# Re-spaced SBUF layout and interleaved token columns for the output projection

A Trainium2 kernel in raw Bass, reviewed for correctness before it was run.

## The reference

~~~python
import math
import jax, jax.numpy as jnp
from jax import lax
import numpy as np
D_MODEL = 2048
BATCH = 1
SEQ = 512
DEPTH = 1
A_HEADS = 8
A_HEAD_DIM = 64
A_V_DIM = 2 * A_HEAD_DIM
A_WIDTH = A_HEADS * A_V_DIM
B_HEADS = 8
B_Q_LORA = 512
B_KV_LORA = 512
B_NOPE = 128
B_ROPE = 64
B_V_DIM = 128
B_WIDTH = B_HEADS * B_V_DIM
N_BRANCH = 2
ROPE_THETA = 10000.0
NORM_EPS = 1e-6
SUBLN_EPS = 1e-5
Q_BLOCK = 128
A_Q_COLS = A_HEADS * 2 * A_HEAD_DIM
A_K_COLS = A_HEADS * 2 * A_HEAD_DIM
A_V_COLS = A_WIDTH
A_G_COLS = A_WIDTH
B_CQ_COLS = B_Q_LORA
B_CKV_COLS = B_KV_LORA
B_KR_COLS = B_ROPE
B_G_COLS = B_WIDTH
MERGE_COLS = N_BRANCH * D_MODEL
_SIZES = [A_Q_COLS, A_K_COLS, A_V_COLS, A_G_COLS, B_CQ_COLS, B_CKV_COLS, B_KR_COLS, B_G_COLS, MERGE_COLS]
IN_COLS = sum(_SIZES)
SPLIT_POINTS = [int(v) for v in np.cumsum(_SIZES)[:-1]]
kernel_name = "hybrid_diffattn_mla_gated_encoder"
def _rmsnorm(x, g, eps=NORM_EPS):
    xf = x.astype(jnp.float32)
    y = xf * lax.rsqrt(jnp.mean(xf * xf, axis=-1, keepdims=True) + eps)
    return y.astype(x.dtype) * g
def _lambda_init(layer_idx):
    return 0.8 - 0.6 * math.exp(-0.3 * layer_idx)
def _alibi_slopes(n_heads):
    return jnp.asarray([2.0 ** (-8.0 * (h + 1) / n_heads) for h in range(n_heads)], dtype=jnp.float32)
def _rope_cos_sin(pos):
    half = B_ROPE // 2
    inv = ROPE_THETA ** (-jnp.arange(half, dtype=jnp.float32) / half)
    ang = pos.astype(jnp.float32)[..., None] * inv
    return jnp.cos(ang), jnp.sin(ang)
def _apply_rope(t, cos, sin):
    half = t.shape[-1] // 2
    t1 = t[..., :half].astype(jnp.float32)
    t2 = t[..., half:].astype(jnp.float32)
    out = jnp.concatenate([t1 * cos - t2 * sin, t1 * sin + t2 * cos], axis=-1)
    return out.astype(t.dtype)
def _to_blocks(t):
    b, s = t.shape[0], t.shape[1]
    nb = s // Q_BLOCK
    return t.reshape(b, nb, Q_BLOCK, *t.shape[2:]).swapaxes(0, 1)
def _from_blocks(t):
    nb, b = t.shape[0], t.shape[1]
    return t.swapaxes(0, 1).reshape(b, nb * Q_BLOCK, *t.shape[3:])
def _diff_attention(q1, q2, k1, k2, v, pos_f, lam, slopes):
    scale = A_HEAD_DIM ** -0.5
    def one_block(args):
        qb1, qb2, pb = args
        dist = jnp.abs(pb[:, :, None] - pos_f[:, None, :])
        bias = -slopes[None, :, None, None] * dist[:, None]
        s1 = jnp.einsum('bqhd,bkhd->bhqk', qb1, k1).astype(jnp.float32) * scale + bias
        s2 = jnp.einsum('bqhd,bkhd->bhqk', qb2, k2).astype(jnp.float32) * scale + bias
        p = jax.nn.softmax(s1, axis=-1) - lam * jax.nn.softmax(s2, axis=-1)
        return jnp.einsum('bhqk,bkhe->bqhe', p.astype(v.dtype), v)
    out = lax.map(one_block, (_to_blocks(q1), _to_blocks(q2), _to_blocks(pos_f)))
    return _from_blocks(out)
def _mla_attention(q_nope, q_rope, k_nope, k_rope, v):
    scale = (B_NOPE + B_ROPE) ** -0.5
    def one_block(args):
        qn, qr = args
        s = (jnp.einsum('bqhd,bkhd->bhqk', qn, k_nope)
             + jnp.einsum('bqhr,bkr->bhqk', qr, k_rope)).astype(jnp.float32) * scale
        p = jax.nn.softmax(s, axis=-1)
        return jnp.einsum('bhqk,bkhe->bqhe', p.astype(v.dtype), v)
    out = lax.map(one_block, (_to_blocks(q_nope), _to_blocks(q_rope)))
    return _from_blocks(out)
def setup_inputs(seed: int = 0) -> dict:
    key = jax.random.key(seed)
    ks = jax.random.split(key, 20)
    f32 = jnp.float32
    nrm = lambda k, shape, fan_in: jax.random.normal(k, shape, f32) * (fan_in ** -0.5)
    gain = lambda k, shape: 1.0 + 0.02 * jax.random.normal(k, shape, f32)
    x = jax.random.normal(ks[0], (BATCH, SEQ, D_MODEL), f32)
    offsets = jax.random.randint(ks[1], (BATCH, 1), 0, 1024, dtype=jnp.int32)
    positions = (jnp.arange(SEQ, dtype=jnp.int32)[None, :] + offsets).astype(jnp.int32)
    return {
        "x": x,
        "positions": positions,
        "norm_g": gain(ks[2], (DEPTH, D_MODEL)),
        "w_in": nrm(ks[3], (DEPTH, D_MODEL, IN_COLS), D_MODEL),
        "lam_q1": 0.1 * jax.random.normal(ks[4], (DEPTH, A_HEAD_DIM), f32),
        "lam_k1": 0.1 * jax.random.normal(ks[5], (DEPTH, A_HEAD_DIM), f32),
        "lam_q2": 0.1 * jax.random.normal(ks[6], (DEPTH, A_HEAD_DIM), f32),
        "lam_k2": 0.1 * jax.random.normal(ks[7], (DEPTH, A_HEAD_DIM), f32),
        "a_subln_g": gain(ks[8], (DEPTH, A_V_DIM)),
        "w_oa": nrm(ks[9], (DEPTH, A_WIDTH, D_MODEL), A_WIDTH),
        "q_norm_g": gain(ks[10], (DEPTH, B_Q_LORA)),
        "w_uq": nrm(ks[11], (DEPTH, B_Q_LORA, B_HEADS * (B_NOPE + B_ROPE)), B_Q_LORA),
        "kv_norm_g": gain(ks[12], (DEPTH, B_KV_LORA)),
        "w_ukv": nrm(ks[13], (DEPTH, B_KV_LORA, B_HEADS * (B_NOPE + B_V_DIM)), B_KV_LORA),
        "w_ob": nrm(ks[14], (DEPTH, B_WIDTH, D_MODEL), B_WIDTH),
        "w_out": nrm(ks[15], (DEPTH, D_MODEL, D_MODEL), D_MODEL),
        "final_g": gain(ks[16], (D_MODEL,)),
    }
def reference(x, positions, norm_g, w_in, lam_q1, lam_k1, lam_q2, lam_k2, a_subln_g, w_oa,
              q_norm_g, w_uq, kv_norm_g, w_ukv, w_ob, w_out, final_g):
    b, s, _ = x.shape
    pos_f = positions.astype(jnp.float32)
    slopes = _alibi_slopes(A_HEADS)
    cos, sin = _rope_cos_sin(positions)
    for layer in range(DEPTH):
        lam_init = _lambda_init(layer)
        h = _rmsnorm(x, norm_g[layer])
        proj = h @ w_in[layer]
        aq, ak, av, ag, cq, ckv, kr, bg, mg = jnp.split(proj, SPLIT_POINTS, axis=-1)
        aq = aq.reshape(b, s, A_HEADS, 2, A_HEAD_DIM)
        ak = ak.reshape(b, s, A_HEADS, 2, A_HEAD_DIM)
        av = av.reshape(b, s, A_HEADS, A_V_DIM)
        lam = (jnp.exp(jnp.sum(lam_q1[layer].astype(jnp.float32) * lam_k1[layer].astype(jnp.float32)))
               - jnp.exp(jnp.sum(lam_q2[layer].astype(jnp.float32) * lam_k2[layer].astype(jnp.float32)))
               + lam_init)
        oa = _diff_attention(aq[..., 0, :], aq[..., 1, :], ak[..., 0, :], ak[..., 1, :], av,
                             pos_f, lam, slopes)
        oa = _rmsnorm(oa, a_subln_g[layer], SUBLN_EPS) * (1.0 - lam_init)
        ya = (oa.reshape(b, s, A_WIDTH) * jax.nn.silu(ag)) @ w_oa[layer]
        q = (_rmsnorm(cq, q_norm_g[layer]) @ w_uq[layer]).reshape(b, s, B_HEADS, B_NOPE + B_ROPE)
        kv = (_rmsnorm(ckv, kv_norm_g[layer]) @ w_ukv[layer]).reshape(b, s, B_HEADS, B_NOPE + B_V_DIM)
        q_nope, q_rope = q[..., :B_NOPE], q[..., B_NOPE:]
        k_nope, vb = kv[..., :B_NOPE], kv[..., B_NOPE:]
        q_rope = _apply_rope(q_rope, cos[:, :, None, :], sin[:, :, None, :])
        k_rope = _apply_rope(kr, cos, sin)
        ob = _mla_attention(q_nope, q_rope, k_nope, k_rope, vb)
        yb = (ob.reshape(b, s, B_WIDTH) * jax.nn.silu(bg)) @ w_ob[layer]
        ga, gb = jnp.split(mg, 2, axis=-1)
        merged = jax.nn.sigmoid(ga) * ya + jax.nn.sigmoid(gb) * yb
        x = x + merged @ w_out[layer]
    return _rmsnorm(x, final_g)
_drawn_inputs = setup_inputs
def setup_inputs(seed=0):
    import zlib
    import numpy as np
    out = dict(_drawn_inputs(seed))
    spreads = {}
    factors = {'norm_g': 5.261,
     'lam_k1': 6.959,
     'lam_q2': 7.335,
     'lam_k2': 2.81,
     'a_subln_g': 8.0,
     'q_norm_g': 8.0,
     'kv_norm_g': 8.0,
     'final_g': 2.904}
    for name, (base, spread) in spreads.items():
        noise = np.random.default_rng([zlib.crc32(name.encode()), seed]).standard_normal(out[name].shape)
        drawn = base * np.exp(spread * noise) if base else spread * noise
        out[name] = __import__('jax').numpy.asarray(drawn.astype(out[name].dtype))
    for name, factor in factors.items():
        out[name] = (out[name] * factor).astype(out[name].dtype)
    return out
~~~

## The kernel before

This version passed the check below.

Parts that the change does not touch are left out, as marked.

~~~python
import math
from collections import namedtuple
from contextlib import ExitStack
import concourse.bass as bass
from concourse import mybir
F32 = mybir.dt.float32
F32R = mybir.dt.float32r
I32 = mybir.dt.int32
ALU = mybir.AluOpType
ACT = mybir.ActivationFunctionType
AX_X = mybir.AxisListType.X
P = 128
SEQ, D_MODEL = 512, 2048
TOK = SEQ // P
KT = D_MODEL // P
HEADS = 8
A_DIM, B_NOPE, B_ROPE = 64, 128, 64
LORA = 512
LT = LORA // P
AQ, AK, AV, AG = 0, 1024, 2048, 3072
CQ, CKV, KR, BG, MG = 4096, 4608, 5120, 5184, 6208
A_SCALE = A_DIM ** -0.5
B_SCALE = (B_NOPE + B_ROPE) ** -0.5
LAM_INIT = 0.8 - 0.6 * math.exp(-0.3 * 0)
SLOPE0, SLOPE_RATIO = 2.0 ** (-8.0 / HEADS), 2.0 ** (-8.0 / HEADS)
NORM_EPS, SUBLN_EPS = 1e-6, 1e-5
SLOTS = 4
AHEAD = 2
A_STEPS, C_STEPS, B_STEPS = 6, 8, 4
A_READS = 3
A_READ0 = HEADS * A_READS
C0 = HEADS * A_STEPS
KR_STEP, VB_STEP = 2, 4
C_TURN_AT = (4, 4, 5, 5, 8, 9, 10, 11)
C_TURN_BANK = (2, 3, 4, 5, 2, 3, 2, 3)
VB_COPIES = 2 * 4
B_READS = 3
B_READ0 = A_READ0 + 1
B0 = C0 + C_STEPS
Y0 = B0 + B_STEPS * HEADS - 2
Y_UNITS = [(0, 0), (1, 0), (0, 1), (1, 1), (2, 0), (2, 1), (3, 0), (3, 1)]
U_STEPS = 4
Y_STEPS = U_STEPS * len(Y_UNITS)
Y_END = Y0 + Y_STEPS
TURN_AT = {13: (0, 1), 14: (2, 3), 17: (4, 5), 18: (6, 7), 25: (8, 9), 26: (10, 11)}
TURN_OUT = (12, 13, 14, 15)
GATED_AT = {2: (8, 9), 3: (12,), 4: (10, 11, 13), 5: (14, 15)}
HALF_T, HALF_K = SEQ // 2, KT // 2
M_GROUPS, GROUP = 5, 1024
OUT_G = M_GROUPS
M_RAW, M_HI = 6, 3
OWN_RAW = 4
V_SPLIT = 4
PASSES = [("V0", 0, range(V_SPLIT)), ("V", 0, range(V_SPLIT, HALF_K)), ("V1", 0, range(V_SPLIT))]
PASSES += [(kind, g, range(HALF_K)) for g in range(M_GROUPS) for kind in ("X", "Y")]
L_STEPS = KT // 4
OUT_PASSES = [("C", OUT_G, range(L_STEPS)), ("X", OUT_G, range(HALF_K)), ("Y", OUT_G, range(HALF_K)),
              ("L", OUT_G, range(L_STEPS))]
MID = 512
class MergeStep:
    def __init__(self, n, kind, g, i, first, final, n_sums):
        self.n, self.kind, self.g, self.k = n, kind, g, i
        self.hi = n % M_HI
        self.first, self.final = first, final
        self.sums = n_sums
        self.parts = 3 if kind == "X" else 4
def merge_steps():
    steps, n_sums = [], 0
    for kind, g, ks in PASSES + OUT_PASSES:
        for i in ks:
            n_sums += kind in ("X", "Y")
            steps.append(MergeStep(len(steps), kind, g, i, i == ks[0], i == ks[-1], n_sums))
    n_merge = len(steps) - sum(len(ks) for _, _, ks in OUT_PASSES)
    turn = [0] * M_RAW
    free = [0] * OWN_RAW + [HALF_K + V_SPLIT] * (M_RAW - OWN_RAW)
    for st in steps:
        if st.n == n_merge:
            free = [0] * OWN_RAW + [n_merge + L_STEPS] * (M_RAW - OWN_RAW)
        shared = HALF_K + V_SPLIT <= st.n < n_merge - M_RAW or n_merge + L_STEPS <= st.n < len(steps) - L_STEPS
        slots = range(M_RAW if shared else OWN_RAW)
        if st.n == len(steps) - L_STEPS - 1:
            slots = range(OWN_RAW, M_RAW)
        st.raw = min(slots, key=lambda slot: free[slot])
        turn[st.raw] += 1
        st.landed, st.free_at = 32 * turn[st.raw], free[st.raw]
        free[st.raw] = st.n + 1
        if st.n >= n_merge:
            st.hi = (st.n - n_merge) % M_HI
    steps[-1].hi = M_HI
    return steps, n_merge
MERGE, N_MERGE = merge_steps()
OUT0, N_ALL = N_MERGE, len(MERGE)
MID_SPLIT, MID_END = OUT0 + L_STEPS + HALF_K, OUT0 + L_STEPS + 2 * HALF_K
V_STEPS = HALF_K + V_SPLIT
V_HALF = HALF_K - 1
def end_of(kind, g):
    return max(st.n for st in MERGE if st.kind == kind and st.g == g) + 1
FIRST_END = [end_of("X", g) for g in range(M_GROUPS + 1)]
SECOND_END = [end_of("Y", g) for g in range(M_GROUPS + 1)]
SHARED_END = max(st.n for st in MERGE[:N_MERGE] if st.raw >= OWN_RAW) + 1
LATE_AT = (N_MERGE - 3, N_MERGE - 2)
LOW_FIRST = [V_STEPS + i for i in range(4)] + SECOND_END[:M_GROUPS - 1]
LOW_FIRST += [OUT0 + L_STEPS + i for i in range(3)] + [MID_SPLIT]
assert SHARED_END < LATE_AT[0]
UNIT_PAIR = [0, 1, 2, 3, 4, 5, 6, 7, 4, 5, 6, 7, 0, 1, 2, 3]
UNIT_BANK = [2, 3, 4, 5, 6, 7, 4, 5, 6, 7, 4, 5, 6, 7, 4, 5]
EARLY_UNITS = 6
TURN_X_AT = {0: (6,), 1: (7,), 2: (8, 9, 10, 11), 3: (12, 13, 14, 15)}
RAW_AT, SUMS_AT, S12_LO_AT, S34_LO_AT = 4, 5, 6, 7
S12_HI_AT, S34_HI_AT, STORE_A21_AT = 5, 6, 4
C_SQUARE_AT, C_SCALE_AT, C_VAR_AT = (8, 9, 12, 13), (11, 12, 15, 16), (10, 14)
# ... lines 112 to 114 left out
GATED_ORDER = [head for step in sorted(GATED_AT) for head in GATED_AT[step]]
HALVED = (0, 3)
def his_by(n):
    return n + 1 + sum(s <= n for s in HALVED)
WARM_UP, WARM_UP_TURN = 20, 2
ROUND_1 = 1.5 * 2.0 ** 23
ROUND_2048 = 1.5 * 2.0 ** 34
PI_DOWN = 3.1415925
FINAL_STORES = [(1, "last", slice(3 * SEQ, 4 * SEQ)), (2, "start", slice(0, MID))]
X_PARTS = [(0, slice(0, D_MODEL // 2)), (0, slice(D_MODEL // 2, D_MODEL)), (1, slice(0, D_MODEL // 2)),
           (1, slice(D_MODEL // 2, D_MODEL)), (2, slice(0, D_MODEL)), (3, slice(0, D_MODEL))]
X_SPLIT = 2
X_HOME = [2, 3, 0, 1]
HALF_PIECE = SEQ
class Piece:
    def __init__(self, first, loop=0, stride=0):
        self.first = first
        self.slot = first % SLOTS
        self.n = loop * stride + first
        self.turn = loop * (stride // SLOTS) + first // SLOTS
    def after(self, k):
        return self.n + (k + 1)
Place = namedtuple("Place", "hi lo a21 a22 s12_raw s12_lo s12_hi s34_raw s34_lo s34_hi duos turn")
class Head:
    def __init__(self, h, base, loop=0):
        self.h, self.base, self.loop = h, base, loop
        self.own = (base // A_STEPS) % 2
    def piece(self, s):
        return Piece(self.base + s, self.loop, 2 * A_STEPS)
def pair_of_heads(i):
    return Head(i * 2 + 2, 2 * A_STEPS, i), Head(i * 2 + 3, 3 * A_STEPS, i)
def hybrid_encoder(nc, x, positions, norm_g, w_in, lam_q1, lam_k1, lam_q2, lam_k2, a_subln_g, w_oa,
                   q_norm_g, w_uq, kv_norm_g, w_ukv, w_ob, w_out, final_g, consts, out):
    ctx = ExitStack()
    with ctx:
        KB = 1024
        base = (nc.sbuf_base + 2 * KB - 1) // (2 * KB) * (2 * KB)
        def at(name, kb, shape, dt=F32):
            return nc.alloc_sbuf_tensor_at(name, shape, dt, offset=base + int(kb * KB))
        def sem(name):
            return ctx.enter_context(nc.semaphore(name))
        h_hi = at("h_hi", 0, [P, KT, SEQ], F32R)
        h_lo = at("h_lo", 32, [P, KT, SEQ], F32R)
        h_raw = at("h_raw", 32, [P, KT, SEQ])
        spare = at("spare", 0, [P, KT, SEQ])
        h_raw1 = at("h_raw1", 144, [P, KT, HALF_T])
        m_raw = at("m_raw", 64, [P, OWN_RAW, 4 * SEQ])
        m_lo = at("m_lo", 64, [P, OWN_RAW, 4 * SEQ], F32R)
        square_junk = at("square_junk", 96, [P, D_MODEL])
        s12_raw = at("s12_raw", 96, [P, HALF_K, 2, HALF_T])
        s12_lo = at("s12_lo", 96, [P, HALF_K, 2, HALF_T], F32R)
        s12_hi = at("s12_hi", 112, [P, HALF_K, 2, HALF_T], F32R)
        x_tok_in = at("x_tok_in", 128, [P, TOK, D_MODEL])
        s34_hi = at("s34_hi", 128, [P, HALF_K, 2, HALF_T], F32R)
# ... lines 169 to 178 left out
        dist = at("dist", 88, [P, TOK, SEQ])
        w_raw = at("w_raw", 96, [P, SLOTS, 1024])
        w_lo = at("w_lo", 96, [P, SLOTS, 1024], F32R)
        w_hi = at("w_hi", 112, [P, SLOTS, 1024], F32R)
        c_hi = at("c_hi", 128, [P, 2 * LT, SEQ], F32R)
        rope_n = at("rope_n", 128, [P, SEQ])
        c_lo = at("c_lo", 144, [P, 2 * LT, SEQ], F32R)
        ga_hi = at("ga_hi", 0, [P, HEADS, SEQ], F32R)
        ga_lo = at("ga_lo", 16, [P, HEADS, SEQ], F32R)
        merged = at("merged", 32, [P, 2, TOK, SEQ])
        sig = at("sig", 48, [P, 2, TOK, SEQ])
        mg_lo = at("mg_lo", 64, [P, KT, SEQ], F32R)
        mg_hi = at("mg_hi", 128, [P, KT, SEQ], F32R)
        gb_hl = at("gb_hl", 160, [P, HEADS, 2, SEQ], F32R)
        part = at("part", 192, [P, TOK, SEQ])
        o_raw = at("o_raw", 0, [P, OWN_RAW, 4 * SEQ])
        o_lo = at("o_lo", 0, [P, OWN_RAW, 4 * SEQ], F32R)
        o_spare = at("o_spare", 128, [P, KT, SEQ])
        o_spare2 = at("o_spare2", 64, [P, KT, SEQ])
        o_hi = [at(f"o_hi{i}", kb, [P, 4 * SEQ], F32R) for i, kb in enumerate((48, 120, 112, 176))]
        o_a21 = at("o_a21", 192, [P, HALF_K, HALF_T])
        o_a22 = at("o_a22", 56, [P, HALF_K, HALF_T])
        o_s12_raw = at("o_s12_raw", 96, [P, HALF_K, 2, HALF_T])
        o_s12_lo = at("o_s12_lo", 96, [P, HALF_K, 2, HALF_T], F32R)
        o_s12_hi = at("o_s12_hi", 160, [P, HALF_K, 2, HALF_T], F32R)
        o_s34_raw = at("o_s34_raw", 176, [P, HALF_K, 2, HALF_T])
        o_s34_lo = at("o_s34_lo", 176, [P, HALF_K, 2, HALF_T], F32R)
        o_s34_hi = at("o_s34_hi", 32, [P, HALF_K, 2, HALF_T], F32R)
        o_p1 = at("o_p1", 192, [P, 2, SEQ])
        o_u2 = at("o_u2", 196, [P, 2, SEQ])
        o_w = at("o_w", 56, [P, 2, SEQ])
        o_x = at("o_x", 60, [P, 2, SEQ])
        o_keep = at("o_keep", 200, [P, 2, SEQ])
        o_junk = at("o_junk", 200, [P, 2 * SEQ])
        mid = at("mid", 160, [P, TOK, 2 * SEQ])
        start = at("start", 96, [P, TOK, SEQ])
        start_y = at("start_y", 104, [P, TOK, SEQ])
        last_x = at("last_x", 32, [P, TOK, SEQ])
        fg = at("fg", 40, [P, D_MODEL])
        kr_sum = at("kr_sum", 160, [P, SEQ])
        q_hl = at("q_hl", 160, [P, 2, SEQ], F32R)
        k_hl = at("k_hl", 164, [P, 2, SEQ], F32R)
        qa = at("qa", 160, [P, 2, SEQ], F32R)
        ka = at("ka", 164, [P, 2, SEQ], F32R)
        ka_lo = at("ka_lo", 198, [P, 2, SEQ], F32R)
        vT = at("vT", 168, [P, SEQ])
        vT_lo = at("vT_lo", 168, [P, SEQ], F32R)
# ... lines 226 to 233 left out
        vb_keep = at("vb_keep", 182, [P, TOK, SEQ])
        oT = at("oT", 190, [P, SEQ])
        eg = at("eg", 192, [P, SEQ])
        cos_t = at("cos_t", 194, [P, SEQ])
        sin_t = at("sin_t", 196, [P, SEQ])
        kr_hi = at("kr_hi", 198, [P, SEQ], F32R)
        kr_lo = at("kr_lo", 200, [P, SEQ], F32R)
        qr_hl = at("qr_hl", 202, [P, SEQ], F32R)
        v_raw = at("v_raw", 202, [P, TOK, P])
        ones_sq = at("ones_sq", 204, [P, P], F32R)
        cst = at("cst", 204.5, [P, P + 2])
        small = at("small", 205.03125, [P, 160])
        pos_i = at("pos_i", 182, [P, SEQ], I32)
        pos_f = at("pos_f", 184, [P, SEQ])
        lam_in = at("lam_in", 186, [P, 6, A_DIM])
        assert base + 206 * KB - 336 <= nc.sbuf_usable_end
        ident = cst[:, 0:P]
        inv_freq, rope_sign = cst[:, P:P + 1], cst[:, P + 1:P + 2]
        g_in = small[:, 0:KT]
        g_q, g_kv = small[:, 16:20], small[:, 20:24]
        g_sub = small[:, 24:25]
        lam = small[:, 25:26]
        ones = small[:, 26:27]
        mhalf = small[:, 27:31]
        pos_q = small[:, 31:35]
        x_ss, x_var, x_rstd = small[:, 35:39], small[:, 39:43], small[:, 43:47]
        mx, nm = small[:, 47:55], small[:, 55:63]
        sums, rs = small[:, 63:71], small[:, 71:79]
        c_ss, c_var, c_rstd = small[:, 99:107], small[:, 107:115], small[:, 139:147]
        f_ss = small[:, 99:115]
        f_sum, f_var, f_rstd = small[:, 115:119], small[:, 119:123], small[:, 123:127]
# ... lines 265 to 271 left out
        duo = [ctx.enter_context(nc.psum_tensor(f"duo{i}", [P, 2 * SEQ], F32)) for i in range(4)]
        bank = [duo[i // 2][:, (i % 2) * SEQ:(i % 2 + 1) * SEQ] for i in range(8)]
        h_place = Place(h_hi, h_lo, h_raw1[:, 0:HALF_K, :], h_raw1[:, HALF_K:KT, :], s12_raw, s12_lo, s12_hi,
                        s34_raw, s34_lo, s34_hi, duo, 0)
        mg_place = Place(mg_hi, mg_lo, o_a21, o_a22, o_s12_raw, o_s12_lo, o_s12_hi, o_s34_raw, o_s34_lo, o_s34_hi,
                         [duo[2], duo[3], duo[0], duo[1]], 1)
        def place_of(g):
            return mg_place if g == OUT_G else h_place
        c_d = nc.dram_tensor("compressed", (SEQ, 2 * LORA), F32, kind="Internal").ap()
        v_d = nc.dram_tensor("values", (SEQ, HEADS * P), F32, kind="Internal").ap()
        a21_d = nc.dram_tensor("h_part", (P, HALF_K * HALF_T), F32, kind="Internal").ap()
        start_d = nc.dram_tensor("start_columns", (SEQ, MID), F32, kind="Internal").ap()
        sig_d = nc.dram_tensor("gates", (SEQ, 2 * D_MODEL), F32, kind="Internal").ap()
        ACC = bank[0:2]
        SC = bank[2:6]
        TR = bank[6]
        OB = bank[7]
# ... lines 289 to 292 left out
        g_in_in, gains_in, lambdas_in = sem("g_in_in"), sem("gains_in"), sem("lambdas_in")
        x_in = [sem(f"x_in{i}") for i in range(len(X_PARTS))]
        pos_in, cst_in = sem("pos_in"), sem("cst_in")
        ones_set = sem("ones_set")
# ... lines 297 to 359 left out
        LOW, HIGH = slice(0, 64), slice(64, P)
        BH = HEADS
        def b_banks(pair):
            return (ACC[1], ACC[0]) if pair[1] == LOW else (ACC[0], ACC[1])
        LAST_PAIR = (HEADS // 2 - 1, HIGH)
# ... lines 365 to 374 left out
        def lo_of(st, p0, p1):
            if st.n >= OUT0:
                return blocks(o_lo, mg_hi, mg_lo, st, p0, p1)
            return blocks(m_lo, h_hi, h_lo, st, p0, p1)
        def hi_of(st, p0, p1):
            own = o_hi[st.hi] if st.n >= OUT0 else m_hi[:, st.hi, :]
            return own[:, p0 * SEQ:p1 * SEQ].rearrange("p (a b) -> p a b", b=HALF_T)
        L_BANK = [6, 7, 0, 1]
        def y_bank(u, t):
            return bank[t % 2] if u == 0 else bank[4 * (u % 2) + t]
        def turn_bank(kt):
            return bank[kt] if kt < 4 else bank[4 + kt % 4]
        def group_cols(g, half):
# ... lines 388 to 390 left out
        def _(sp):
# ... lines 392 to 582 left out
            for t in range(TOK):
                for n, part_name, cols in FINAL_STORES:
                    sp.wait_ge(scaled_v, t * 2 + n)
                    part_of = {"last": last_x, "start": start}[part_name]
                    sp.dma_start(out[0, t * P:(t + 1) * P, cols], part_of[:, t, :]).then_inc(stored, 16)
            sp.wait_ge(stored, 16 * TOK * (len(FINAL_STORES) + 1))
        @block.gpsimd
        def _(pool):
# ... lines 591 to 596 left out
            def rsqrt(dst, src, ready, n, done):
                pool.wait_ge(ready, n)
                pool.tensor_tensor(dst, src, mhalf[:, 0:src.shape[1]], ALU.pow).then_inc(done, 1)
            for t in range(TOK):
                rsqrt(x_rstd[:, t:t + 1], x_var[:, t:t + 1], x_var_ready, t + 1, x_rstd_ready)
# ... lines 602 to 623 left out
        def _(act):
            def split_hi(piece, cols=2 * HALF_PIECE):
                act.wait_ge(landed[piece.slot], (piece.turn + 1) * 32)
                act.activation(w_hi[:, piece.slot, 0:cols], w_raw[:, piece.slot, 0:cols], ACT.Copy
                               ).then_inc(hi_ready, 1)
# ... lines 629 to 701 left out
            def merge_hi(n):
# ... lines 703 to 715 left out
                elif n >= M_HI:
                    act.wait_ge(m_used, n - (M_HI - 1))
                act.activation(hi_of(st, 0, st.parts), raw_of(st, 0, st.parts), ACT.Copy).then_inc(m_hi_ready, 1)
            def half_hi(n, half):
                st = MERGE[n]
# ... lines 721 to 733 left out
            def late_hi(j, place=h_place):
# ... lines 735 to 741 left out
                ks = slice(4 * j, 4 * j + 4)
                act.activation(place.hi[:, ks, HALF_T:SEQ], whole[:, ks, HALF_T:SEQ], ACT.Copy).then_inc(late_hi_ready, 1)
            def s12_hi_of(j, place=h_place):
                act.wait_ge(s2_ready, 2 * place.turn + j + 1)
                ks = slice(4 * j, 4 * j + 4)
                act.activation(place.s12_hi[:, ks, :, :], place.s12_raw[:, ks, :, :], ACT.Copy).then_inc(s12_hi_ready, 1)
            def s34_hi_of(j, place=h_place):
                act.wait_ge(s3_ready, 2 * place.turn + j + 1)
                act.wait_ge(s4_ready, 2 * place.turn + j + 1)
                if place.turn:
                    act.wait_ge(m_turned, KT)
                ks = slice(4 * j, 4 * j + 4)
                act.activation(place.s34_hi[:, ks, :, :], place.s34_raw[:, ks, :, :], ACT.Copy).then_inc(s34_hi_ready, 1)
            def store_a21(place=h_place):
                act.wait_ge(h_raw_ready, 4 * 2 * (place.turn + 1))
                if place.turn:
                    act.wait_ge(a21_moved, 32)
# ... lines 759 to 800 left out
            def keep_start(t):
# ... lines 802 to 805 left out
                if t >= 2:
                    act.wait_ge(start_out[t % 2], 16)
                act.activation(o_keep[:, t % 2, :], bank[t][:, :], ACT.Copy).then_inc(v_kept, 1)
                act.wait_ge(v_kept, TOK + VB_COPIES + t + 1)
                act.dma_start(start_d[t * P:(t + 1) * P, :], o_keep[:, t % 2, :]).then_inc(start_out[t % 2], 16)
            def keep_p2(g):
# ... lines 812 to 816 left out
                act.activation(post_z[:, :], duo[0][:, :], ACT.Copy).then_inc(p2_ready, 1)
            def block_out(buf, g, low, right, done):
                cols = group_cols(g, right) if g else slice(right * SEQ, (right + 1) * SEQ)
                act.dma_start((sig_d if g else v_d)[low * HALF_T:(low + 1) * HALF_T, cols].rearrange(
# ... lines 821 to 1020 left out
            def b_step(s, h, pair, cur, prev):
                H = h + BH
# ... lines 1023 to 1085 left out
            def merged_hi(kt):
                act.wait_ge(m_turned, kt + 1)
                act.activation(mg_hi[:, kt, :], turn_bank(kt)[:, :], ACT.Copy).then_inc(mg_hi_ready, 1)
            for s in range(Y_STEPS):
                if s >= Y_STEPS - AHEAD:
# ... lines 1091 to 1156 left out
        def _(dve):
# ... lines 1158 to 1298 left out
            def late_lo(j, place=h_place):
                whole = o_spare2 if place.turn else h_raw
                ks = slice(4 * j, 4 * j + 4)
                dve.wait_ge(late_hi_ready, 2 * place.turn + j + 1)
                dve.tensor_tensor(place.lo[:, ks, HALF_T:SEQ], whole[:, ks, HALF_T:SEQ],
                                  place.hi[:, ks, HALF_T:SEQ].bitcast(F32), ALU.subtract).then_inc(late_lo_ready, 1)
            def whole_of(j, place=h_place):
                if place.turn:
# ... lines 1307 to 1310 left out
                else:
                    dve.wait_ge(h_lo_ready, len(UNIT_PAIR))
                ks = slice(4 * j, 4 * j + 4)
                low = slice(HALF_K + 4 * j, HALF_K + 4 * j + 4)
# ... lines 1315 to 1332 left out
            def s12_lo_of(j, place=h_place):
                dve.wait_ge(s12_hi_ready, 2 * place.turn + j + 1)
                dve.wait_ge(s4_ready, 2 * place.turn + j + 1)
                ks = slice(4 * j, 4 * j + 4)
                dve.tensor_tensor(place.s12_lo[:, ks, :, :], place.s12_raw[:, ks, :, :], place.s12_hi[:, ks, :, :].bitcast(F32),
                                  ALU.subtract).then_inc(s12_lo_ready, 1)
            def s34_lo_of(j, place=h_place):
                dve.wait_ge(s34_hi_ready, 2 * place.turn + j + 1)
                ks = slice(4 * j, 4 * j + 4)
                dve.tensor_tensor(place.s34_lo[:, ks, :, :], place.s34_raw[:, ks, :, :], place.s34_hi[:, ks, :, :].bitcast(F32),
# ... lines 1343 to 1384 left out
            def out_u2_w():
# ... lines 1386 to 1389 left out
                dve.wait_ge(u2_ready, OUT_G + 1)
                dve.tensor_tensor(o_w[:, :, :], oc, o_u2[:, :, :], ALU.add).then_inc(w_ready, 1)
            def out_u3_c22():
                dve.wait_ge(b_full, 2 * OUT_G + 2)
                dve.wait_ge(w_ready, OUT_G + 1)
                dve.tensor_tensor(o_u2[:, :, :], ob, o_u2[:, :, :], ALU.add)
                dve.tensor_tensor(o_x[:, :, :], ob, o_w[:, :, :], ALU.add).then_inc(c22_ready, 1)
            def out_c12():
                dve.wait_ge(c_full, OUT_G + 1)
                dve.wait_ge(c22_ready, OUT_G + 1)
                dve.tensor_tensor(o_w[:, :, :], oc, o_w[:, :, :], ALU.add).then_inc(c12_ready, 1)
            def out_c21_c11():
                dve.wait_ge(m_used, MID_END)
# ... lines 1403 to 1623 left out
            def b_step(s, h, pair, cur, prev):
                H = h + BH
# ... lines 1626 to 1687 left out
            def gate_y(u, t):
# ... lines 1689 to 1693 left out
                if t == 0:
                    dve.wait_ge(sig_in[u % 2], 16 * (u // 2 + 1))
                    if branch == 0 and cb >= 2:
                        dve.wait_ge(m_turned, 4 * (cb - 1))
                    if branch and cb:
                        dve.wait_ge(merged_ready, TOK * cb)
                dst = merged[:, cb % 2, t, :] if branch == 0 else part[:, t, :]
                dve.tensor_tensor(dst, y_bank(u, t)[:, :], sig[:, u % 2, t, :], ALU.mult).then_inc(y_read, 1)
# ... lines 1702 to 1796 left out
            def add_x(t):
                dve.wait_ge(chunk_done, (TOK - 1) + t + 1)
                dve.wait_ge(last_in, 16)
                dve.tensor_tensor(last_x[:, t, :], bank[L_BANK[t]][:, :], last_x[:, t, :], ALU.add).then_inc(x_added, 1)
            def variance(t):
                dve.wait_ge(f_squared, 2 * TOK + t + 1)
# ... lines 1803 to 1815 left out
        def _(pe):
            def three(dst, lhs_hi, lhs_lo, rhs_hi, rhs_lo, start, stop):
                pe.matmul(dst, lhs_hi, rhs_hi, start=start, stop=False)
                pe.matmul(dst, lhs_hi, rhs_lo, start=False, stop=False)
                return pe.matmul(dst, lhs_lo, rhs_hi, start=False, stop=stop)
            def tile(piece, c0, width=P):
                return w_hi[:, piece.slot, c0:c0 + width], w_lo[:, piece.slot, c0:c0 + width]
            def project(piece, dst, half, halves, rhs_hi, rhs_lo, k0, midway=None):
                pe.wait_ge(lo_ready, piece.after(0))
                for k in range(8):
# ... lines 1826 to 1831 left out
            def scores_a(head, t, first):
# ... lines 1833 to 1838 left out
                for m, dst in enumerate((a, b)):
                    pe.matmul(dst[:, :], qa[:, m, q], ka[:, m, :], start=True, stop=False)
                for m, dst in enumerate((a, b)):
                    last = pe.matmul(dst[:, :], qa[:, m, q], ka_lo[:, m, :], start=False, stop=True)
                last.then_inc(scored, 1)
            def scores_b(h, t, prev):
                H = h + BH
# ... lines 1846 to 1858 left out
                pe.matmul(dst, qr_hl[:, q], kr_lo[:, :], start=False, stop=True).then_inc(scored, 1)
            def turn(src, dst, done):
                for k in range(TOK):
                    last = pe.transpose(dst[:, k * P:(k + 1) * P], src[:, k * P:(k + 1) * P], ident)
                last.then_inc(done, 1)
            def turn_p_a(head, t):
                pe.wait_ge(p_ready, tile_no(head, t))
                if t:
                    pe.wait_ge(pt_lo_ready, tile_no(head, t) - 1)
                elif not isinstance(head, int) or head > 0:
                    pe.wait_ge(o_normed, head)
                turn(e[:, t % 2, 0, :], TR, p_turned)
            def turn_p_b(head, t):
                pe.wait_ge(p_ready, tile_no(head, t))
                turn(e_b[:, t % 2, :], SC[t], p_turned)
            def pv(head, pair, in_a=False):
                if in_a and pair == 0 and (not isinstance(head, int) or head > 0):
                    pe.wait_ge(o_copied, head)
                pe.wait_ge(pt_lo_ready, tile_no(head, 2 * pair + 1))
                pe.wait_ge(v_lo_ready, head + 1)
                for k in range(TOK):
                    last = three(OB[:, pair * 2 * P:(pair + 1) * 2 * P], v_hl[:, 0, k, :], v_hl[:, 1, k, :],
                                 pt[:, 0, k, :], pt[:, 1, k, :], k == 0, k == TOK - 1)
                last.then_inc(pv_done, 1)
# ... lines 1883 to 1887 left out
            def turn_unit(i, t):
                for j in range(2):
                    k = 2 * UNIT_PAIR[i] + j
                    c = j * HALF_T + (t % 2) * P
                    last = pe.transpose(bank[UNIT_BANK[i]][:, c:c + P], x_tok_in[:, X_HOME[t], k * P:(k + 1) * P], ident)
                return last
            def turn_whole(i):
# ... lines 1895 to 1900 left out
            for _ in range(WARM_UP):
                pe.matmul(bank[0][:, 0:P], ident, ident, start=True, stop=True)
            pe.wait_ge(x_normed, 1)
            for i in range(EARLY_UNITS):
                turn_unit(i, 0)
            for _ in range(WARM_UP_TURN):
                pe.matmul(bank[0][:, 0:P], ident, ident, start=True, stop=True)
            for i in range(EARLY_UNITS):
                pe.wait_ge(x_normed, 2 if i < HALF_K // 2 else 3)
                turn_unit(i, 1).then_inc(x_turned, 1)
            def block_of(place, which, k, j):
                if which in ("S1", "S2", "S3", "S4"):
                    i = int(which[1]) - 1
                    c = slice(j * P, (j + 1) * P)
                    high, low = ((place.s12_hi, place.s12_lo), (place.s34_hi, place.s34_lo))[i // 2]
                    return high[:, k, i % 2, c], low[:, k, i % 2, c]
                k0, t0 = {"A11": (0, 0), "A12": (HALF_K, 0), "A22": (HALF_K, HALF_T)}[which]
                c = slice(t0 + j * P, t0 + (j + 1) * P)
                return place.hi[:, k0 + k, c], place.lo[:, k0 + k, c]
            def product(st, duo_no, which, part_no):
                place = place_of(st.g)
                dst = place.duos["ABCD".index(duo_no)]
                w_high, w_low = hi_of(st, part_no, part_no + 1), lo_of(st, part_no, part_no + 1)
                for j in range(2):
                    hi, lo = block_of(place, which, st.k, j)
                    last = three(dst[:, j * SEQ:(j + 1) * SEQ], hi, lo, w_high, w_low, st.first, st.final)
                return last
            def start_columns(st):
                if st.k < KT // 4 - 1:
                    pe.wait_ge(mg_lo_ready, 4 * st.k + 4)
                else:
                    pe.wait_ge(mg_lo_ready, KT)
                for t in range(TOK):
                    if st.first:
                        pe.wait_ge(y_read, TOK * 6 + t + 1)
                    q = slice(t * P, (t + 1) * P)
                    for j in range(4):
                        kt = 4 * st.k + j
                        last = three(bank[t][:, :], mg_hi[:, kt, q], mg_lo[:, kt, q], hi_of(st, j, j + 1),
                                     lo_of(st, j, j + 1), kt == 0, kt == KT - 1)
                    if st.final and t < TOK - 1:
                        last.then_inc(chunk_done, 1)
                return last
            def values(st, half):
                i = st.k
                if half == 0:
                    pe.wait_ge(h_lo_ready, i + 1)
                    first_k, last_k = 0, KT - 1
                else:
                    if st.n == V_SPLIT:
                        pe.wait_ge(h_lo_ready, len(UNIT_PAIR))
                    first_k, last_k = 2 * V_SPLIT, 2 * V_SPLIT - 1
                for j in range(2):
                    k = 2 * i + j
# ... lines 1955 to 1958 left out
                    for t in (2 * half, 2 * half + 1):
# ... lines 1960 to 1962 left out
                        for c in range(2):
                            if st.n == 0 and j == 0 and t == 0:
                                pe.wait_ge(m_lo_first, c + 1)
                            w_high, w_low = hi_of(st, 2 * j + c, 2 * j + c + 1), lo_of(st, 2 * j + c, 2 * j + c + 1)
                            last = three(bank[2 * t + c][:, :], h_hi[:, k, q], h_lo[:, k, q], w_high, w_low,
                                         k == first_k, k == last_k)
                return last
            def merge_product(n):
# ... lines 1971 to 1986 left out
                if st.kind == "X":
                    if (g == 0 or middle) and k % 4 == 0:
                        pe.wait_ge(s12_lo_ready, 2 * place_of(g).turn + k // 4 + 1)
                    def p1():
                        if st.first and g and not middle:
# ... lines 1992 to 2025 left out
                else:
                    if (g == 0 or middle) and k % 4 == 0:
                        pe.wait_ge(s34_lo_ready, 2 * place_of(g).turn + k // 4 + 1)
                    def p4():
                        if st.first and middle:
# ... lines 2031 to 2181 left out
            def up(piece, c0, dst, which, stride=2 * P):
                for k in range(LT):
                    hi, lo = tile(piece, k * stride + c0)
                    last = three(dst[:, :], hi, lo, c_hi[:, which * LT + k, :], c_lo[:, which * LT + k, :],
                                 k == 0, k == LT - 1)
                return last
            def b_extras(s, h, pair, cur, prev):
                H = h + BH
# ... lines 2190 to 2238 left out
            def y_block(u, i, t, halves):
                branch = Y_UNITS[u][1]
                g_hi, g_lo = (ga_hi, ga_lo) if branch == 0 else (gb_hl[:, :, 0, :], gb_hl[:, :, 1, :])
                q = slice(t * P, (t + 1) * P)
                for k in range(2):
                    hi, lo = tile(Piece(Y0 + U_STEPS * u + i), k * SEQ, SEQ)
                    kt = 2 * i + k
                    last = three(y_bank(u, t)[:, :], g_hi[:, kt, q], g_lo[:, kt, q], hi, lo, kt == 0, kt == HEADS - 1)
                if i == U_STEPS - 1 and t < TOK - 1:
                    last.then_inc(y_done, 1)
                return last
            def turn_merged(kt):
                cb, c = kt // 4, kt % 4
                pe.wait_ge(merged_ready, TOK * (cb + 1))
                for t in range(TOK):
                    last = pe.transpose(turn_bank(kt)[:, t * P:(t + 1) * P], merged[:, cb % 2, t, c * P:(c + 1) * P], ident)
                last.then_inc(m_turned, 1)
            pe.wait_ge(acc_read, last_h * B_READS + B_READ0 + 2)
            for s in range(U_STEPS):
                pe.wait_ge(ga_lo_ready, s + 1)
                for i in (2 * (s % 2), 2 * (s % 2) + 1):
                    pe.wait_ge(lo_ready, Piece(Y0 + i).after(0))
                    for t in (2 * (s // 2), 2 * (s // 2) + 1):
                        if s == 0 and t == 1 and i == 0:
                            pe.wait_ge(acc_read, last_h * B_READS + B_READ0 + 3)
                        if s == 2 and i == 0:
                            pe.wait_ge(y_read, t - 1)
                        last = y_block(0, i, t, 2)
                        if t == TOK - 1:
                            last.then_inc(used, 1)
                if s < 2:
# ... lines 2270 to 2282 left out
                            pe.wait_ge(y_read, TOK)
                        if u in (3, 6):
                            pe.wait_ge(y_read, TOK * (u - 2) + t + 1)
                        if u in (4, 5, 7):
                            pe.wait_ge(mg_lo_ready, {4: 0, 5: 4, 7: 8}[u] + t + 1)
                    last = y_block(u, i, t, 4)
                last.then_inc(used, 1)
                for kt in TURN_AT.get(s, ()):
                    turn_merged(kt)
            for n in range(OUT0, MID_END):
                merge_product(n).then_inc(m_used, 1)
                if n == OUT0:
                    for kt in TURN_OUT:
                        turn_merged(kt)
            for t in range(TOK):
                q = slice(t * P, (t + 1) * P)
                if t == 0:
                    pe.wait_ge(c22_ready, OUT_G + 1)
                if t == 2:
                    pe.wait_ge(c12_ready, OUT_G + 1)
                    pe.wait_ge(late_lo_ready, 4)
                for n in range(MID_END, N_ALL):
                    st = MERGE[n]
                    if t == 0:
                        pe.wait_ge(m_lo_ready, n + 1)
                    for j in range(4):
                        kt = 4 * st.k + j
                        last = three(bank[L_BANK[t]][:, :], mg_hi[:, kt, q], mg_lo[:, kt, q], hi_of(st, j, j + 1),
                                     lo_of(st, j, j + 1), kt == 0, kt == KT - 1)
                last.then_inc(chunk_done, 1)
_INS = ['x', 'positions', 'norm_g', 'w_in', 'lam_q1', 'lam_k1', 'lam_q2', 'lam_k2', 'a_subln_g', 'w_oa',
        'q_norm_g', 'w_uq', 'kv_norm_g', 'w_ukv', 'w_ob', 'w_out', 'final_g']
def kernel(**inputs):
    import numpy as _np
    import concourse.bacc as _bacc
    from concourse import mybir as _mybir
    from concourse.bass_utils import run_bass_kernel_spmd as _run
    consts = _np.zeros((P, P + 2), _np.float32)
    consts[:, 0:P] = _np.eye(P)
    half = B_ROPE // 2
    for m in range(P):
        consts[m, P] = 10000.0 ** (-(m % half) / half)
        consts[m, P + 1] = -1.0 if m % B_ROPE < half else 1.0
    nc = _bacc.Bacc("TRN2", target_bir_lowering=False, num_devices=1)
    arrays, args = {}, []
    for name, a in [(n, inputs[n]) for n in _INS] + [("consts", consts)]:
        a = _np.ascontiguousarray(a)
        arrays[f"in_{name}_dram"] = a
        args.append(nc.dram_tensor(f"in_{name}_dram", a.shape, _mybir.dt.from_np(a.dtype), kind="ExternalInput").ap())
    args.append(nc.dram_tensor("out_0_dram", (1, SEQ, D_MODEL), _mybir.dt.float32, kind="ExternalOutput").ap())
# ... lines 2333 to 2336 left out
~~~

## The change

The change re-spaces the SBUF map. The base is rounded to 512 bytes, 512 bytes of room open at 32, 64 and 128 KB, and the output phase's weight buffers, with the scratch beside them, move up by `MOVED_BY` = 160 bytes so that they start at a different offset within a 512-byte span from the activations they are multiplied with. The transposes of `merged` now interleave two 128-token tiles within each 256-column half. Every stationary read of `mg_hi`, `mg_lo` and their sums takes every second column through `of_pair`. The arithmetic and the schedule are meant to stay the same.

~~~diff
--- before.py
+++ after.py
@@ -45,8 +45,11 @@
 TURN_AT = {13: (0, 1), 14: (2, 3), 17: (4, 5), 18: (6, 7), 25: (8, 9), 26: (10, 11)}
 TURN_OUT = (12, 13, 14, 15)
 GATED_AT = {2: (8, 9), 3: (12,), 4: (10, 11, 13), 5: (14, 15)}
 HALF_T, HALF_K = SEQ // 2, KT // 2
+BANKS, ROOM_AT, MOVED_BY = 512, (32, 64, 128), 160
+def of_pair(columns, j):
+    return columns.rearrange("p (c j) -> p j c", j=2)[:, j]
 M_GROUPS, GROUP = 5, 1024
 OUT_G = M_GROUPS
 M_RAW, M_HI = 6, 3
 OWN_RAW = 4
@@ -147,11 +150,12 @@
                    q_norm_g, w_uq, kv_norm_g, w_ukv, w_ob, w_out, final_g, consts, out):
     ctx = ExitStack()
     with ctx:
         KB = 1024
-        base = (nc.sbuf_base + 2 * KB - 1) // (2 * KB) * (2 * KB)
-        def at(name, kb, shape, dt=F32):
-            return nc.alloc_sbuf_tensor_at(name, shape, dt, offset=base + int(kb * KB))
+        base = (nc.sbuf_base + BANKS - 1) // BANKS * BANKS
+        def at(name, kb, shape, dt=F32, off=0):
+            room = BANKS * sum(kb >= edge for edge in ROOM_AT)
+            return nc.alloc_sbuf_tensor_at(name, shape, dt, offset=base + int(kb * KB) + room + off)
         def sem(name):
             return ctx.enter_context(nc.semaphore(name))
         h_hi = at("h_hi", 0, [P, KT, SEQ], F32R)
         h_lo = at("h_lo", 32, [P, KT, SEQ], F32R)
@@ -190,25 +194,25 @@
         mg_lo = at("mg_lo", 64, [P, KT, SEQ], F32R)
         mg_hi = at("mg_hi", 128, [P, KT, SEQ], F32R)
         gb_hl = at("gb_hl", 160, [P, HEADS, 2, SEQ], F32R)
         part = at("part", 192, [P, TOK, SEQ])
-        o_raw = at("o_raw", 0, [P, OWN_RAW, 4 * SEQ])
-        o_lo = at("o_lo", 0, [P, OWN_RAW, 4 * SEQ], F32R)
+        o_raw = at("o_raw", 0, [P, OWN_RAW, 4 * SEQ], off=MOVED_BY)
+        o_lo = at("o_lo", 0, [P, OWN_RAW, 4 * SEQ], F32R, MOVED_BY)
         o_spare = at("o_spare", 128, [P, KT, SEQ])
         o_spare2 = at("o_spare2", 64, [P, KT, SEQ])
-        o_hi = [at(f"o_hi{i}", kb, [P, 4 * SEQ], F32R) for i, kb in enumerate((48, 120, 112, 176))]
+        o_hi = [at(f"o_hi{i}", kb, [P, 4 * SEQ], F32R, MOVED_BY) for i, kb in enumerate((48, 120, 112, 176))]
         o_a21 = at("o_a21", 192, [P, HALF_K, HALF_T])
-        o_a22 = at("o_a22", 56, [P, HALF_K, HALF_T])
+        o_a22 = at("o_a22", 56, [P, HALF_K, HALF_T], off=MOVED_BY)
         o_s12_raw = at("o_s12_raw", 96, [P, HALF_K, 2, HALF_T])
         o_s12_lo = at("o_s12_lo", 96, [P, HALF_K, 2, HALF_T], F32R)
         o_s12_hi = at("o_s12_hi", 160, [P, HALF_K, 2, HALF_T], F32R)
         o_s34_raw = at("o_s34_raw", 176, [P, HALF_K, 2, HALF_T])
         o_s34_lo = at("o_s34_lo", 176, [P, HALF_K, 2, HALF_T], F32R)
         o_s34_hi = at("o_s34_hi", 32, [P, HALF_K, 2, HALF_T], F32R)
         o_p1 = at("o_p1", 192, [P, 2, SEQ])
         o_u2 = at("o_u2", 196, [P, 2, SEQ])
-        o_w = at("o_w", 56, [P, 2, SEQ])
-        o_x = at("o_x", 60, [P, 2, SEQ])
+        o_w = at("o_w", 56, [P, 2, SEQ], off=MOVED_BY)
+        o_x = at("o_x", 60, [P, 2, SEQ], off=MOVED_BY)
         o_keep = at("o_keep", 200, [P, 2, SEQ])
         o_junk = at("o_junk", 200, [P, 2 * SEQ])
         mid = at("mid", 160, [P, TOK, 2 * SEQ])
         start = at("start", 96, [P, TOK, SEQ])
@@ -245,9 +249,9 @@
         small = at("small", 205.03125, [P, 160])
         pos_i = at("pos_i", 182, [P, SEQ], I32)
         pos_f = at("pos_f", 184, [P, SEQ])
         lam_in = at("lam_in", 186, [P, 6, A_DIM])
-        assert base + 206 * KB - 336 <= nc.sbuf_usable_end
+        assert base + 206 * KB + len(ROOM_AT) * BANKS - 336 <= nc.sbuf_usable_end
         ident = cst[:, 0:P]
         inv_freq, rope_sign = cst[:, P:P + 1], cst[:, P + 1:P + 2]
         g_in = small[:, 0:KT]
         g_q, g_kv = small[:, 16:20], small[:, 20:24]
@@ -1912,10 +1916,15 @@
                 if which in ("S1", "S2", "S3", "S4"):
                     i = int(which[1]) - 1
                     c = slice(j * P, (j + 1) * P)
                     high, low = ((place.s12_hi, place.s12_lo), (place.s34_hi, place.s34_lo))[i // 2]
+                    if place.turn:
+                        return of_pair(high[:, k, i % 2, :], j), of_pair(low[:, k, i % 2, :], j)
                     return high[:, k, i % 2, c], low[:, k, i % 2, c]
                 k0, t0 = {"A11": (0, 0), "A12": (HALF_K, 0), "A22": (HALF_K, HALF_T)}[which]
+                if place.turn:
+                    half = slice(t0, t0 + HALF_T)
+                    return of_pair(place.hi[:, k0 + k, half], j), of_pair(place.lo[:, k0 + k, half], j)
                 c = slice(t0 + j * P, t0 + (j + 1) * P)
                 return place.hi[:, k0 + k, c], place.lo[:, k0 + k, c]
             def product(st, duo_no, which, part_no):
                 place = place_of(st.g)
@@ -1924,20 +1933,22 @@
                 for j in range(2):
                     hi, lo = block_of(place, which, st.k, j)
                     last = three(dst[:, j * SEQ:(j + 1) * SEQ], hi, lo, w_high, w_low, st.first, st.final)
                 return last
+            def merged_tile(kt, t):
+                half = slice(t // 2 * HALF_T, (t // 2 + 1) * HALF_T)
+                return of_pair(mg_hi[:, kt, half], t % 2), of_pair(mg_lo[:, kt, half], t % 2)
             def start_columns(st):
                 if st.k < KT // 4 - 1:
                     pe.wait_ge(mg_lo_ready, 4 * st.k + 4)
                 else:
                     pe.wait_ge(mg_lo_ready, KT)
                 for t in range(TOK):
                     if st.first:
                         pe.wait_ge(y_read, TOK * 6 + t + 1)
-                    q = slice(t * P, (t + 1) * P)
                     for j in range(4):
                         kt = 4 * st.k + j
-                        last = three(bank[t][:, :], mg_hi[:, kt, q], mg_lo[:, kt, q], hi_of(st, j, j + 1),
+                        last = three(bank[t][:, :], *merged_tile(kt, t), hi_of(st, j, j + 1),
                                      lo_of(st, j, j + 1), kt == 0, kt == KT - 1)
                     if st.final and t < TOK - 1:
                         last.then_inc(chunk_done, 1)
                 return last
@@ -2250,9 +2261,10 @@
             def turn_merged(kt):
                 cb, c = kt // 4, kt % 4
                 pe.wait_ge(merged_ready, TOK * (cb + 1))
                 for t in range(TOK):
-                    last = pe.transpose(turn_bank(kt)[:, t * P:(t + 1) * P], merged[:, cb % 2, t, c * P:(c + 1) * P], ident)
+                    half = slice(t // 2 * HALF_T, (t // 2 + 1) * HALF_T)
+                    last = pe.transpose(of_pair(turn_bank(kt)[:, half], t % 2), merged[:, cb % 2, t, c * P:(c + 1) * P], ident)
                 last.then_inc(m_turned, 1)
             pe.wait_ge(acc_read, last_h * B_READS + B_READ0 + 2)
             for s in range(U_STEPS):
                 pe.wait_ge(ga_lo_ready, s + 1)
@@ -2294,9 +2306,8 @@
                 if n == OUT0:
                     for kt in TURN_OUT:
                         turn_merged(kt)
             for t in range(TOK):
-                q = slice(t * P, (t + 1) * P)
                 if t == 0:
                     pe.wait_ge(c22_ready, OUT_G + 1)
                 if t == 2:
                     pe.wait_ge(c12_ready, OUT_G + 1)
@@ -2306,9 +2317,9 @@
                     if t == 0:
                         pe.wait_ge(m_lo_ready, n + 1)
                     for j in range(4):
                         kt = 4 * st.k + j
-                        last = three(bank[L_BANK[t]][:, :], mg_hi[:, kt, q], mg_lo[:, kt, q], hi_of(st, j, j + 1),
+                        last = three(bank[L_BANK[t]][:, :], *merged_tile(kt, t), hi_of(st, j, j + 1),
                                      lo_of(st, j, j + 1), kt == 0, kt == KT - 1)
                 last.then_inc(chunk_done, 1)
 _INS = ['x', 'positions', 'norm_g', 'w_in', 'lam_q1', 'lam_k1', 'lam_q2', 'lam_k2', 'a_subln_g', 'w_oa',
         'q_norm_g', 'w_uq', 'kv_norm_g', 'w_ukv', 'w_ob', 'w_out', 'final_g']
~~~

## The check

The check is the build for the chip, then a run in the instruction-level simulator with its race detector on. The run must end, and the outputs must be finite and agree with the reference within bounds. The ways it can end:

A. it passes
B. a data race: two accesses to the same memory (SBUF, PSUM or DRAM) that nothing orders, a PSUM bank conflict among them
C. a semaphore race: a wait that different increments can meet, or an increment or clear that is not ordered with a wait and can change what the wait sees
D. deadlock or hang: instructions wait on each other for ever, whether the build finds the cycle, the simulator stops, or the run times out
E. NaN or inf turns up in an output or on the way
F. wrong values: finite, but they differ from the reference by more than the check allows
G. a read of memory that was never written or still holds another tile's data, or an access out of bounds
H. the build refuses the kernel: no space, an operand or instruction that the hardware rules do not allow, or a check of the builder such as low-precision accumulation
I. the chip stops the program with an error

## The review, before the run

**Index mapping.** `turn_merged` puts token tile t at columns `256*(t//2) + 2c + t%2`. `merged_tile(kt, t)` reads exactly those columns. `block_of` with `place.turn` does the same for A11, A12, A22 and for S1 to S4. The visible splits and subtractions between them are elementwise on whole 256-column halves, so the interleave survives. `h_place` has turn 0 and keeps the old slices. Safe.

**Transpose into stride-2 PSUM.** The elements are fp32, so the Trainium skill's PSUM page does not apply its word-pairing rule for 1- and 2-byte transposes. Four transposes already shared one bank, and clearing the written-bits leaves the data. Safe. A builder objection to a step-2 fp32r stationary operand is possible but unlikely.

**Space.** The base falls from a 2 KB to a 512-byte multiple and the rooms add 1536 bytes. The assertion was extended to match. `small` ends at 205.03125 KB + 640 B, inside the bound.

**Unmoved buffers.** `room` is monotone in `kb`, so buffers that were disjoint stay disjoint. In-place pairs (`o_raw`/`o_lo`, `s12_raw`/`s12_lo`) share one offset. Safe.

**Moved buffers.** Each reaches 160 bytes past its old end, and no wait was changed. Most of the tails land as follows:
- `o_raw` ends in the room at 32 KB, `o_a22` and `o_x` in the room at 64 KB, `o_hi[1]` in the room at 128 KB. Safe.
- `o_hi[2]` (112 to 120) now covers the first 160 bytes of `w_hi` slot 2. Y0 = 86, so the last unit's pieces 114 to 117 use slots 2, 3, 0, 1. Slot 2 is free before slots 0 and 1. Safe.
- `o_raw` slots 0 and 2 now reach into head 4 of `ga_hi` and `ga_lo`. Unit 6 reads heads 4 and 5 at its third step. A load gated on heads 0 to 3 alone would race. That wait is not shown.
- `o_hi[3]` reaches into `o_s34_lo[:, 4]`. The wait is not shown, but `m_used >= MID_END` for the preceding step's buffer probably covers it.
- `o_hi[0]` (48 to 56) reaches into 56 KB, and this is the worst case.

**`o_hi[0]` against `sig`.** `sig = at("sig", 48, [P, 2, TOK, SEQ])` puts `sig[:, 0]` at 48 to 56 and `sig[:, 1]` at 56 to 64. The old `o_hi[0]` covered `sig[:, 0]` exactly. The new one also covers `sig[:, 1, 0, 0:40]`. `gate_y(7, 0)` reads that slice, because `sig[:, u % 2, t, :]` with u = 7 selects index 1.

The first output step uses `o_hi[0]` and has four parts, so ACT writes all 8 KB. ACT's branch `if s >= Y_STEPS - AHEAD` suggests this split starts at step 30, while PE is still in unit 7. In the first output step, `start_columns` waits on `y_read` only for `TOK * 6 + t + 1`, which is unit 6. `TURN_OUT` is transposed only after step `OUT0`. So the weights are wanted before unit 7 is gated, and `y_read >= 28`, the end of unit 6, would have been enough for the old layout.

With the new tail, nothing visible orders that ACT write with the DMA that fills `sig[:, 1]` for unit 7. Only DVE is seen to wait on `sig_in[1]`. The ACT write is also not visibly held until `gate_y(7, 0)` has read the slice. If it lands first, 40 gate columns per partition become weight values. The race detector should report the overlap before the outputs are compared.

The author gave `o_a22`, `o_w` and `o_x` the same shift, which separates `o_a22` and `o_w` from `o_hi[0]`. The earlier tenant `sig` was left in place.

**Least trust:** the 160-byte tail of `o_hi[0]` over `sig[:, 1]`. The doubt that remains is the hidden first-use wait in `merge_hi`.

A 0.28, B 0.58, C 0.01, D 0.01, E 0.01, F 0.05, G 0.01, H 0.05, I 0.00

Forecast: B

## The result

The version read memory that it had not written, or went out of bounds.

~~~text
RuntimeError: Attempt to read data for sbuf tensor sig_82 (id: 39) accessed memory that's potentially conflicting with
  - o_hi0_91 (line 157, 
~~~

## The repair

A later version passed the same check. Against the failing version:

~~~diff
--- before.py
+++ after.py
@@ -40,19 +40,19 @@
 Y0 = B0 + B_STEPS * HEADS - 2
 Y_UNITS = [(0, 0), (1, 0), (0, 1), (1, 1), (2, 0), (2, 1), (3, 0), (3, 1)]
 U_STEPS = 4
 Y_STEPS = U_STEPS * len(Y_UNITS)
 Y_END = Y0 + Y_STEPS
 TURN_AT = {13: (0, 1), 14: (2, 3), 17: (4, 5), 18: (6, 7), 25: (8, 9), 26: (10, 11)}
 TURN_OUT = (12, 13, 14, 15)
 GATED_AT = {2: (8, 9), 3: (12,), 4: (10, 11, 13), 5: (14, 15)}
 HALF_T, HALF_K = SEQ // 2, KT // 2
-BANKS, ROOM_AT, MOVED_BY = 512, (32, 64, 128), 160
+BANKS, ROOM_AT, MOVED_BY = 512, (32, 64, 128), 64
 def of_pair(columns, j):
     return columns.rearrange("p (c j) -> p j c", j=2)[:, j]
 M_GROUPS, GROUP = 5, 1024
 OUT_G = M_GROUPS
 M_RAW, M_HI = 6, 3
 OWN_RAW = 4
 V_SPLIT = 4
 PASSES = [("V0", 0, range(V_SPLIT)), ("V", 0, range(V_SPLIT, HALF_K)), ("V1", 0, range(V_SPLIT))]
 PASSES += [(kind, g, range(HALF_K)) for g in range(M_GROUPS) for kind in ("X", "Y")]
@@ -184,28 +184,29 @@
         w_raw = at("w_raw", 96, [P, SLOTS, 1024])
         w_lo = at("w_lo", 96, [P, SLOTS, 1024], F32R)
         w_hi = at("w_hi", 112, [P, SLOTS, 1024], F32R)
         c_hi = at("c_hi", 128, [P, 2 * LT, SEQ], F32R)
         rope_n = at("rope_n", 128, [P, SEQ])
         c_lo = at("c_lo", 144, [P, 2 * LT, SEQ], F32R)
         ga_hi = at("ga_hi", 0, [P, HEADS, SEQ], F32R)
         ga_lo = at("ga_lo", 16, [P, HEADS, SEQ], F32R)
         merged = at("merged", 32, [P, 2, TOK, SEQ])
-        sig = at("sig", 48, [P, 2, TOK, SEQ])
+        sig = at("sig", 48, [P, 2, TOK, SEQ], off=2 * MOVED_BY)
         mg_lo = at("mg_lo", 64, [P, KT, SEQ], F32R)
         mg_hi = at("mg_hi", 128, [P, KT, SEQ], F32R)
         gb_hl = at("gb_hl", 160, [P, HEADS, 2, SEQ], F32R)
         part = at("part", 192, [P, TOK, SEQ])
         o_raw = at("o_raw", 0, [P, OWN_RAW, 4 * SEQ], off=MOVED_BY)
         o_lo = at("o_lo", 0, [P, OWN_RAW, 4 * SEQ], F32R, MOVED_BY)
         o_spare = at("o_spare", 128, [P, KT, SEQ])
         o_spare2 = at("o_spare2", 64, [P, KT, SEQ])
-        o_hi = [at(f"o_hi{i}", kb, [P, 4 * SEQ], F32R, MOVED_BY) for i, kb in enumerate((48, 120, 112, 176))]
+        o_hi = [at(f"o_hi{i}", kb, [P, 4 * SEQ], F32R, off)
+                for i, (kb, off) in enumerate(((48, MOVED_BY), (120, MOVED_BY + 32), (112, MOVED_BY - 32), (176, 0)))]
         o_a21 = at("o_a21", 192, [P, HALF_K, HALF_T])
         o_a22 = at("o_a22", 56, [P, HALF_K, HALF_T], off=MOVED_BY)
         o_s12_raw = at("o_s12_raw", 96, [P, HALF_K, 2, HALF_T])
         o_s12_lo = at("o_s12_lo", 96, [P, HALF_K, 2, HALF_T], F32R)
         o_s12_hi = at("o_s12_hi", 160, [P, HALF_K, 2, HALF_T], F32R)
         o_s34_raw = at("o_s34_raw", 176, [P, HALF_K, 2, HALF_T])
         o_s34_lo = at("o_s34_lo", 176, [P, HALF_K, 2, HALF_T], F32R)
         o_s34_hi = at("o_s34_hi", 32, [P, HALF_K, 2, HALF_T], F32R)
         o_p1 = at("o_p1", 192, [P, 2, SEQ])
~~~

## Which parts matter

Each of these was run through the same check:

- only the part of the repair at lines 49 to 49 (from `BANKS, ROOM_AT, MOVED_BY = 512, (32, 64, 128), 160`) of the failing version: read memory that it had not written, or went out of bounds, as before
- only the part of the repair at lines 193 to 193 (from `sig = at("sig", 48, [P, 2, TOK, SEQ])`) of the failing version: passed the check
- only the part of the repair at lines 202 to 202 (from `o_hi = [at(f"o_hi{i}", kb, [P, 4 * SEQ], F32R, MOVED_BY) for i, kb in `) of the failing version: read memory that it had not written, or went out of bounds, as before

## Why

**The fault.** Two lines now disagree about a border inside the gates buffer.

- `sig = at("sig", 48, [P, 2, TOK, SEQ])` has no offset. One index of its second dimension is 4 × 512 × 4 = 8192 bytes. With addresses counted from `base` plus the 512 bytes of room, `sig[:, 0]` is 48 KB to 56 KB and `sig[:, 1]` is 56 KB to 64 KB.
- `o_hi = [at(f"o_hi{i}", kb, [P, 4 * SEQ], F32R, MOVED_BY) ...` puts `o_hi[0]` at 48 KB + 160, also 8192 bytes long. It ends at 56 KB + 160.

Before the change `o_hi[0]` lay, within `sig`, on `sig[:, 0]` alone. Now its last 160 bytes are also `sig[:, 1, 0, 0:40]`.

**The order of events.** The first output step has `hi` 0 and four parts, so ACT's split writes all of `o_hi[0]`. The old layout passed, so that write had to come after the last read of `sig[:, 0]`, which is unit 6 (`sig[:, u % 2, t, :]`). The visible PE wait `y_read, TOK * 6 + t + 1` fits this. The change added no wait.

The remaining read of `sig[:, 1]` is then unit 7, and `gate_y(7, 0)` reads the 40 shared columns. ACT's write came before that read and became the last owner of the bytes. The read of `sig_82` was therefore refused, with `o_hi0_91` named. Had the gates landed after the weights, a later read of those bytes through `o_hi0` would have been the one with a foreign owner.

**What removes it.** `sig = at("sig", 48, [P, 2, TOK, SEQ], off=2 * MOVED_BY)` alone passed. With `MOVED_BY` still 160, `sig[:, 1]` starts at 56 KB + 320 and `o_hi[0]` ends at 56 KB + 160. The two no longer meet, and within `sig` the buffer `o_hi[0]` lies only on `sig[:, 0]` again. This is a cure: the bytes are disjoint, and the old ordering covers what still overlaps. The moved `sig` ends 832 bytes past 64 KB from `base`, inside the 1024 bytes of room that precede the buffers placed at 64 KB.

**What does not.** `MOVED_BY` = 64 alone failed as before: the tail shrinks to 64 bytes, or 16 columns, but still lies on `sig[:, 1]`. The new `o_hi` offsets alone also failed, since `o_hi[0]` keeps `MOVED_BY`, which is still 160 there. Neither line is needed for the check.

The passing run with only `sig` moved also left every other moved buffer at 160. The tails over `w_hi`, `ga_hi`, `ga_lo` and `o_s34_lo` therefore did not fail this check. The interleaved columns were in that run too, so their mapping is sound.

**Not settled.** The message is cut off and names neither instruction. ACT's wait before the first `o_hi[0]` write is left out of the listing. That the reader is `gate_y(7, 0)` follows from the layout and the old version's pass, not from the tool's text. Whether the race detector would also have reported the pair is not shown.

## On a chip

Yes, harm is likely. The code gives the two accesses the same bytes, and in the simulated order the weights landed before the gates were read, so the first 40 columns of unit 7's gates for token tile 0 would be weight values and would enter `part`, which unit 7 writes, and from there presumably `merged` and the product with `w_out`. The Trainium skill's architecture page says that engines run in parallel and that unsynchronised access to the same memory is a real hazard; no chip run is shown.

## The review in hindsight

The review named the place and the arithmetic: "The new one also covers `sig[:, 1, 0, 0:40]`. `gate_y(7, 0)` reads that slice". It then chose another letter, B, and gave G only 0.01.

The step that went wrong is "The race detector should report the overlap before the outputs are compared." It took the absence of a visible order as the absence of any order, and did not ask how the simulator treats the read itself when the write is ordered ahead of it. The sentence before it had that order: "If it lands first, 40 gate columns per partition become weight values."

`sig` and `o_hi[0]` are two allocations over the same bytes. A read through the first after a write through the second is a read of data that belongs to another tensor, and the simulator refuses it at the read itself. The visible code made that order likely. PE starts the first output step after its unit 7 products, the `y_read` wait shown there reaches only to unit 6, and `if s >= Y_STEPS - AHEAD` hints that ACT splits them two steps early.

The other tails it listed, over `w_hi`, `ga_hi`, `ga_lo` and `o_s34_lo`, stayed in place in the run with only `sig` moved, which passed. Its judgement on the interleaved columns was right.

## What to carry to other kernels

When a buffer in a hand-placed memory map is shifted by a few bytes, recompute its end against every tenant of the next region, including the second half of a double buffer whose first half it used to match exactly. The old waits were set for the old overlap and may not cover the new one. Shrinking the shift does not help while a tail remains over data that is still to be read: 64 bytes failed as 160 did, and moving the neighbour's border past the tail passed. Where two allocations alias, a reversed write and read may be refused by the simulator as a read of another tensor's data and not reported as a race.
